# A change to a kernel

A Trainium2 kernel in Tile for eight cores. Each change is traced through the code before it is run; then its result is given, and at the end why.

## The inputs

From the reference program:

~~~python
D_MODEL = 1024
BATCH = 1
SEQ = 256
DEPTH = 2
CHUNK = 64
Q_BLOCK = 128
HEAD_DIM = 64
A_Q_HEADS = D_MODEL // (2 * HEAD_DIM)
A_KV_HEADS = A_Q_HEADS // 4
WINDOW = 128
WINDOW_CHUNKS = WINDOW // CHUNK
B_HEADS = D_MODEL // (2 * HEAD_DIM)
C_HEADS = D_MODEL // HEAD_DIM
MEM_LEN = 256
MEM_HEADS = 4
MEM_HEAD_DIM = D_MODEL // MEM_HEADS
D_FF = 256 * ((8 * D_MODEL // 3 + 255) // 256)
N_EXPERTS = 8
TOP_K = 2
D_EXPERT = 7 * D_MODEL // 2
N_EVEN = (DEPTH + 1) // 2
N_ODD = DEPTH // 2
ALPHA = (2.0 * DEPTH) ** 0.25
BETA = (8.0 * DEPTH) ** -0.25
LN_EPS = 1e-5
FORGET_BIAS_INIT = 3.0
AB_SPLITS = (A_Q_HEADS * HEAD_DIM, A_KV_HEADS * HEAD_DIM, A_KV_HEADS * HEAD_DIM,
             B_HEADS * HEAD_DIM, B_HEADS * HEAD_DIM, B_HEADS * HEAD_DIM)
AB_IN = sum(AB_SPLITS)
AB_OUT = (A_Q_HEADS + B_HEADS) * HEAD_DIM
C_SPLITS = (C_HEADS * HEAD_DIM, C_HEADS * HEAD_DIM, C_HEADS * HEAD_DIM, C_HEADS)
C_IN = sum(C_SPLITS)
C_OUT = C_HEADS * HEAD_DIM
def setup_float32(seed: int = 0) -> dict:
    key = jax.random.key(0)
    ks = jax.random.split(key, 20)
    def nrm(k, shape, scale):
        return jax.random.normal(k, shape, jnp.float32) * scale
    d_inv = D_MODEL ** -0.5
    return {
        "x": nrm(ks[0], (BATCH, SEQ, D_MODEL), 1.0),
        "mem": nrm(ks[1], (BATCH, MEM_LEN, D_MODEL), 1.0),
        "ln_g": 1.0 + nrm(ks[2], (DEPTH, 3, D_MODEL), 0.02),
        "ln_b": nrm(ks[3], (DEPTH, 3, D_MODEL), 0.02),
        "mem_wq": nrm(ks[4], (DEPTH, D_MODEL, D_MODEL), d_inv),
        "mem_wkv": nrm(ks[5], (DEPTH, D_MODEL, 2 * D_MODEL), d_inv),
        "mem_wo": nrm(ks[6], (DEPTH, D_MODEL, D_MODEL), d_inv * BETA),
        "ab_w_in": nrm(ks[7], (N_EVEN, D_MODEL, AB_IN), d_inv),
        "ab_sinks": nrm(ks[8], (N_EVEN, A_Q_HEADS), 1.0),
        "ab_w_out": nrm(ks[9], (N_EVEN, AB_OUT, D_MODEL), AB_OUT ** -0.5 * BETA),
        "c_w_in": nrm(ks[10], (N_ODD, D_MODEL, C_IN), d_inv),
        "c_b_f": FORGET_BIAS_INIT + nrm(ks[11], (N_ODD, C_HEADS), 0.1),
        "c_w_out": nrm(ks[12], (N_ODD, C_OUT, D_MODEL), C_OUT ** -0.5 * BETA),
        "ffn_w_gate": nrm(ks[13], (N_EVEN, D_MODEL, D_FF), d_inv),
        "ffn_w_up": nrm(ks[14], (N_EVEN, D_MODEL, D_FF), d_inv),
        "ffn_w_down": nrm(ks[15], (N_EVEN, D_FF, D_MODEL), D_FF ** -0.5 * BETA),
        "moe_router": nrm(ks[16], (N_ODD, D_MODEL, N_EXPERTS), d_inv),
        "moe_w_gate": nrm(ks[17], (N_ODD, N_EXPERTS, D_MODEL, D_EXPERT), d_inv),
        "moe_w_up": nrm(ks[18], (N_ODD, N_EXPERTS, D_MODEL, D_EXPERT), d_inv),
        "moe_w_down": nrm(ks[19], (N_ODD, N_EXPERTS, D_EXPERT, D_MODEL), D_EXPERT ** -0.5 * BETA),
    }
def setup_float32(seed=0):
    import zlib
    import numpy as np
    out = dict(_drawn_inputs(seed))
    spreads = {}
    factors = {'ab_sinks': 7.991, 'c_b_f': 44.04}
    for name, (base, spread) in spreads.items():
        noise = np.random.default_rng([zlib.crc32(name.encode()), seed]).standard_normal(out[name].shape)
        drawn = base * np.exp(spread * noise) if base else spread * noise
        out[name] = __import__('jax').numpy.asarray(drawn.astype(out[name].dtype))
    for name, factor in factors.items():
        out[name] = (out[name] * factor).astype(out[name].dtype)
    return out
def setup_inputs():
    return {k: jnp.asarray(v).astype(jnp.bfloat16) for k, v in setup_float32(0).items()}
~~~

## The kernel

This version passes the check below.

~~~python
from contextlib import ExitStack
import numpy as np
import concourse.bass as bass
from concourse import mybir
ALL8 = ("core_a", "core_b", "hbm")
G8 = [list(range(8))]
BF = mybir.dt.bfloat16
F32 = mybir.dt.float32
I32 = mybir.dt.int32
U32 = mybir.dt.uint32
ACT = mybir.ActivationFunctionType
ALU = mybir.AluOpType
AX = mybir.AxisListType
ALPHA = 4.0 ** 0.25
EPS = 1e-5
NEG = -1.0e30
def input_shard_spec():
    return {
        "mem_wo": (None, None, ALL8),
        "ab_w_out": (None, None, ALL8),
        "ffn_w_gate": (None, None, ALL8),
        "ffn_w_up": (None, None, ALL8),
        "ffn_w_down": (None, ALL8, None),
        "moe_w_gate": (None, ALL8, None, None),
        "moe_w_up": (None, ALL8, None, None),
        "moe_w_down": (None, ALL8, None, None),
    }
def _np_bf16(a):
    import ml_dtypes
    return np.ascontiguousarray(a.astype(ml_dtypes.bfloat16))
def _const_tables():
    i = np.arange(128)
    smask = np.where(i[:, None] >= i[None, :], NEG, 0.0)
    cmask = np.where(i[None, :] > i[:, None], NEG, 0.0)
    ntri = np.where(i[:, None] >= i[None, :], -1.0, 0.0)
    zero = np.zeros((128, 128))
    rtri = np.where(i[:, None] < i[None, :], 1.0, 0.0)
    iota = np.broadcast_to(np.arange(128.0)[None, :], (128, 128))
    cst = np.concatenate([smask, zero, smask, cmask, zero, cmask, ntri, rtri, iota], axis=1)
    bias = np.full((8, 128, 384), NEG)
    for h in range(8):
        slope = 2.0 ** (-(h + 1.0))
        for q in range(256):
            c, qi = divmod(q, 64)
            for kc in (c - 1, c):
                if kc < 0:
                    continue
                k = np.arange(kc * 64, kc * 64 + 64)
                kj = k - (c - 1) * 64
                v = -slope * np.abs(qi + 64 - kj)
                off = 0 if q < 128 else 128
                bias[h, q % 128, off + k] = v
    return _np_bf16(cst), _np_bf16(bias)
O_SM, O_CM, O_NT, O_RT, O_IO = 0, 384, 768, 896, 1024
N_CST = 1152
NSEM = 23
def kernel(tc, ins, outs):
    nc = tc.nc
    out = outs[0]
    cst_np, bias_np = _const_tables()
    cst_d = nc.inline_tensor(cst_np, name="k_cst")
    id_d = nc.inline_tensor(_np_bf16(np.eye(128)), name="k_id")
    bias_d = nc.inline_tensor(bias_np, name="k_bias")
    e8_d = nc.inline_tensor(np.broadcast_to(np.arange(8, dtype=np.float32)[None, :], (32, 8)).copy(), name="k_e8")
    pid_s = nc.sync.partition_id()
    pid_v = nc.vector.partition_id()
    pid_t = nc.tensor.partition_id()
    SLOTS = 128
    V, S, P, T = nc.vector, nc.scalar, nc.gpsimd, nc.tensor
    def bc(ap, shape):
        return ap.to_broadcast(shape)
    es = ExitStack()
    cp = es.enter_context(tc.sbuf_pool(name="cp", bufs=1))
    wk = es.enter_context(tc.sbuf_pool(name="wk", bufs=1))
    pp = es.enter_context(tc.psum_pool(name="pp", bufs=8))
    def bank(dt=F32, name="pb"):
        return pp.tile([128, 512 if dt == F32 else 1024], dt, name=name, tag="bank")
    EXPLN, SILU = "natural_log_exp_and_others", "silu_and_others"
    ET = mybir.EngineType
    es.enter_context(tc.manual_schedule(engines={ET.PE, ET.Activation, ET.DVE, ET.SP}))
    nc.scalar.preload_act_table_set(EXPLN)
    ident_t = cp.tile([128, 128], BF, name="ident")
    ident = ident_t[:]
    cst = cp.tile([128, N_CST], BF, name="cst")
    abias = cp.tile([128, 384], BF, name="abias")
    ones = cp.tile([128, 128], BF, name="ones")
    nones = cp.tile([128, 128], BF, name="nones")
    lnones = cp.tile([128, 128], BF, name="lnones")
    zeros = cp.tile([128, 512], BF, name="zeros")
    of32 = cp.tile([33, 1], F32, name="of32")
    gb = cp.tile([128, 96], F32, name="gb")
    X = [cp.tile([128, 2048], BF, name="xb%d" % i) for i in range(4)]
    M = [cp.tile([128, 8, 32], BF, name="mx%d" % i) for i in range(2)]
    cmbg = cp.tile([128, 2, 8], BF, name="cmbg")
    pd = cp.tile([128, 2, 8, 4, 32], BF, name="pd")
    def v_o(x):
        return x[:].rearrange("p (r f) -> p r f", r=8)
    def v_rs(x, hf):
        return x[:, hf * 1024:hf * 1024 + 1024].rearrange("p (r c t) -> p r c t", r=8, c=4)
    def v_row(x):
        return x[:].rearrange("p (a d) -> p a d", a=2)
    ar = es.enter_context(tc.sbuf_pool(name="ar", bufs=1))
    def at(kb, shape, name):
        return ar.tile(shape, BF, name=name, offset=int(kb * 1024))
    xrow = [at(2 * i, [128, 1024], "xrow%d" % i) for i in range(2)]
    xT = at(4, [128, 8, 256], "xT")
    win = [at(8 + 2 * i, [128, 8, 128], "win%d" % i) for i in range(3)]
    mrow = [at(24 + 2 * i, [128, 1024], "mrow%d" % i) for i in range(2)]
    mT = at(36, [128, 8, 256], "mT")
    wkv = [(at(14, [128, 8, 256], "wk0"), at(18, [128, 8, 256], "wv0")), (at(40, [128, 8, 256], "wk1"), at(44, [128, 8, 256], "wv1"))]
    wq = [at(28, [128, 8, 256], "wq0"), at(96, [128, 8, 256], "wq1")]
    wo = [at(32, [128, 4, 2, 128], "wo0"), at(100, [128, 4, 2, 128], "wo1")]
    KT = [at(144 + i, [128, 2, 256], "KT%d" % i) for i in range(2)]
    VM = [at(146 + i, [128, 2, 256], "VM%d" % i) for i in range(2)]
    wout = [at(48, [128, 8, 128], "wout0"), at(102, [128, 8, 1024], "wout1")]
    fg = at(72, [128, 8, 352], "fg")
    fu = at(77.5, [128, 8, 352], "fu")
    fd = at(83, [128, 3, 1024], "fd")
    cw = [at(89 + 2 * i, [128, 8, 128], "cw%d" % i) for i in range(3)]
    cwf = at(95, [128, 8, 64], "cwf")
    ld = nc.sync.dma_start
    ld(out=ident_t[:], in_=id_d[:, :])
    for i in range(2):
        ld(out=xrow[i][:], in_=ins["x"][0, i * 128:(i + 1) * 128])
    W = ins["ab_w_in"][0].rearrange("(k p) n -> p k n", p=128)
    for i, (b, sh) in enumerate(((0, 1), (768, 1), (512, 4), (1280, 1), (640, 4), (1792, 1))):
        if i == 4:
            ld(out=cst[:], in_=cst_d[:, :])
            ld(out=abias[:], in_=bias_d[bass.ds(pid_s, 1), :, :].rearrange("a p f -> p (a f)"))
        col = (pid_s // 4) * 64 + b if sh == 4 else pid_s * 64 + b
        ld(out=win[i // 2][:, :, (i % 2) * 64:(i % 2) * 64 + 64], in_=W[:, :, bass.ds(col, 64)])
    sk = cp.tile([128, 1], BF, name="sk")
    ld(out=sk[:], in_=ins["ab_sinks"][0:1, bass.ds(pid_s, 1)].to_broadcast([128, 1]))
    lnr = cp.tile([96, 128], BF, name="lnr")
    ld(out=lnr[0:48, :], in_=ins["ln_g"].rearrange("i l (c p) -> (i l c) p", p=128))
    ld(out=lnr[48:96, :], in_=ins["ln_b"].rearrange("i l (c p) -> (i l c) p", p=128))
    hq = pid_s // 2
    bulk = []
    def add(out_, in_, us=0.8):
        bulk.append((us, lambda: ld(out=out_, in_=in_)))
    def add_k(t, src, n, us):
        st = t.shape[1] // n
        for q in range(n):
            add(t[:, q * st:(q + 1) * st], src[:, q * st:(q + 1) * st], us)
    def add_kv(l):
        kv = ins["mem_wkv"][l].rearrange("(k p) n -> p k n", p=128)
        add_k(wkv[l][0], kv[:, :, bass.ds(hq * 256, 256)], 2, 0.8)
        add_k(wkv[l][1], kv[:, :, bass.ds(hq * 256 + 1024, 256)], 2, 0.8)
    def add_qo(l):
        add_k(wq[l], ins["mem_wq"][l].rearrange("(k p) n -> p k n", p=128)[:, :, bass.ds(hq * 256, 256)], 2, 0.8)
        add(wo[l][:], ins["mem_wo"][l].rearrange("(h p j) n -> p h j n", h=4, j=2))
    for i in range(2):
        add(mrow[i][:], ins["mem"][0, i * 128:(i + 1) * 128])
    add_kv(0)
    W0 = ins["ab_w_out"][0]
    add(wout[0][0:64], W0[0:512].rearrange("(r p) n -> p r n", p=64))
    add(wout[0][64:128], W0[512:1024].rearrange("(r p) n -> p r n", p=64))
    n_w0 = sum(b[0] for b in bulk)
    add_qo(0)
    for t, w in ((fg, "ffn_w_gate"), (fu, "ffn_w_up")):
        add_k(t, ins[w][0].rearrange("(k p) n -> p k n", p=128), 4, 0.55)
    Wd = ins["ffn_w_down"][0]
    add_k(fd[:, 0:2], Wd[0:256].rearrange("(k p) n -> p k n", p=128), 2, 0.8)
    add(fd[0:96, 2], Wd[256:352], 0.6)
    add_kv(1)
    NB = 7
    wgb, wub, wdb = [], [], []
    place = [120, 48, 0, 24, 72, 96, 120]
    def add_block(b):
        f0, o = b * 512, place[b]
        wg_ = at(o, [128, 8, 512], "wg%d" % b)
        wu_ = at(o + 8, [128, 8, 512], "wu%d" % b)
        wd_ = at(o + 16, [128, 4, 1024], "wd%d" % b)
        wgb.append(wg_)
        wub.append(wu_)
        wdb.append(wd_)
        for t, w in ((wg_, "moe_w_gate"), (wu_, "moe_w_up")):
            src = ins[w][0, 0].rearrange("(k p) f -> p k f", p=128)
            add_k(t, src[:, :, f0:f0 + 512], 4, 0.8)
        src = ins["moe_w_down"][0, 0, f0:f0 + 512].rearrange("(k p) n -> p k n", p=128)
        add_k(wd_, src, 4, 0.8)
    cwf2 = cp.tile([128, 8, 2], BF, name="cwf2")
    bfr = cp.tile([33, 1], BF, name="bfr")
    rtb = cp.tile([128, 8, 8], BF, name="rtb")
    e8 = cp.tile([32, 8], F32, name="e8")
    def add_l1():
        W = ins["c_w_in"][0].rearrange("(k p) n -> p k n", p=128)
        add(cwf2[:], W[:, :, bass.ds(pid_s * 2 + 3072, 2)], 0.45)
        for i in range(3):
            add_k(cw[i], W[:, :, bass.ds(pid_s * 128 + 1024 * i, 128)], 2, 0.73)
        add(bfr[0:1, :], ins["c_b_f"][0:1, bass.ds(pid_s * 2, 1)], 0.1)
        add(bfr[32:33, :], ins["c_b_f"][0:1, bass.ds(pid_s * 2 + 1, 1)], 0.1)
        src = ins["c_w_out"][0].rearrange("(r p) n -> p r n", p=128)
        add_k(wout[1], src, 8, 0.8)
        add_qo(1)
        add(rtb[:], ins["moe_router"][0].rearrange("(k p) e -> p k e", p=128), 0.45)
        add(e8[:], e8_d[:, :], 0.1)
    add_block(0)
    add_l1()
    for b in range(1, NB):
        add_block(b)
    def pump(us, gate=None):
        while bulk and us > 0.3:
            t, f = bulk.pop(0)
            us -= t
            d = f()
            if gate is not None:
                tc.add_manual_dep(d.ins, gate.ins.name, mybir.DependencyInfo(mybir.DependencyClass.Sync, mybir.DependencyReason.DATA), reason="pace")
    V.memset(zeros[:], 0.0)
    V.memset(ones[:], 1.0)
    V.memset(nones[:], -1.0)
    V.memset(lnones[:], 1.0 / 1024.0)
    V.memset(of32[:], 1.0)
    V.memset(bfr[:], 0.0)
    P.memset(cwf[:], 0.0)
    skf = cp.tile([128, 1], F32, name="skf")
    pump(n_w0)
    xall = [t[:] for t in X] + [t[:] for t in M] + [cmbg[:]]
    coll = tc.collective(replica_groups=G8, sems=NSEM, shared_outs=xall)
    cc = coll.__enter__()
    sems = list(cc.sems)
    def exch(dst, src, **pat):
        s = sems.pop(0)
        inc = cc.remote_dma_broadcast_einops(dst, src, remote_sem=s, **pat)
        cc.wait_inc(s, inc, acquire=[dst])
    def a2a(dst, src):
        exch(dst[:], src[:], rearrange="R p S t -> S p R t")
    def gather_h(x, hb):
        for hf in range(2):
            exch(v_rs(x, hf), hb[:, hf * 4:hf * 4 + 4], repeat="R p c t -> S p R c t")
    def h_of(x):
        return lambda k: v_rs(x, k // 4)[:, :, k % 4, :]
    def gather_o(x, o):
        exch(v_o(x), o[:], repeat="R p f -> S p R f")
    def redscat(x, hf):
        exch(v_rs(x, hf), pd[:, hf], rearrange="R p S c t -> S p R c t")
    def warm(n):
        if n:
            pw = bank(name="pwarm")
            for _ in range(n):
                T.matmul(pw[:], zeros[:, 0:128], zeros[:], start=True, stop=True)
    def transposes(src_of, dst_of, rows, name):
        pa_, pb_ = bank(BF, name + "a"), bank(BF, name + "b")
        for k in range(8):
            b_, i_ = (pa_, k) if k < 5 else (pb_, k - 5)
            T.transpose(b_[0:rows, i_ * 128:(i_ + 1) * 128], src_of(k), ident)
        g = V.tensor_copy(dst_of(0, 5), pa_[0:rows, 0:640].rearrange("p (k t) -> p k t", k=5))
        S.copy(dst_of(5, 8), pb_[0:rows, 0:384].rearrange("p (k t) -> p k t", k=3))
        return g
    W_A2A, W_AG, W_LN1, W_LN2 = 3, 6, 3, 9
    warm(5)
    for j in range(2):
        transposes(lambda k: xrow[j][:, k * 128:(k + 1) * 128], lambda a, b: xT[:, a:b, j * 128:(j + 1) * 128], 128, "pxT")
    def g_of(i, l):
        o = (i * 3 + l) * 8
        return gb[:, o:o + 8]
    def b_of(i, l):
        o = 48 + (i * 3 + l) * 8
        return gb[:, o:o + 8]
    def layer_norm(hres, mix, i, l, want_f32=True, fill_pe=None, table=None, send=None, after_sq=None, wl=(0, 0)):
        sh = [128, 8, 32]
        g, b = g_of(i, l), b_of(i, l)
        r = wk.tile(sh, F32, name="ln_r", tag="k1", bufs=6)
        V.scalar_tensor_tensor(r[:], hres[:], ALPHA, mix, ALU.mult, ALU.add)
        rr = wk.tile(sh, BF, name="ln_rr", tag="k1", bufs=6)
        V.tensor_copy(rr[:], r[:])
        rq = wk.tile(sh, BF, name="ln_rq", tag="k1", bufs=6)
        S.square(rq[:], r[:])
        if after_sq:
            after_sq()
        warm(wl[0])
        pm, pq_ = bank(name="pmean"), bank(name="psq")
        for t_, x_ in ((pm, rr), (pq_, rq)):
            for c in range(8):
                T.matmul(t_[:, 0:32], lnones[:], x_[:, c, :], start=(c == 0), stop=(c == 7))
        fp_ = fill_pe[0]() if fill_pe else None
        warm(wl[1])
        mq = wk.tile([128, 32], F32, name="ln_mq")
        V.tensor_copy(mq[:], pm[:, 0:32])
        m2 = wk.tile([128, 32], F32, name="ln_m2")
        S.square(m2[:], mq[:])
        y = wk.tile(sh, F32, name="ln_y", tag="k1", bufs=6)
        V.tensor_sub(y[:], r[:], bc(mq[:].unsqueeze(1), sh))
        var = wk.tile([128, 32], F32, name="ln_var")
        V.tensor_sub(var[:], pq_[:, 0:32], m2[:])
        V.tensor_scalar(var[:], var[:], 0.0, EPS, ALU.max, ALU.add)
        S.activation(var[:], var[:], ACT.Ln)
        rstd = wk.tile([128, 32], F32, name="ln_rstd")
        S.activation(rstd[:], var[:], ACT.Exp, scale=-0.5)
        V.tensor_mul(y[:], y[:], bc(g.unsqueeze(2), sh))
        V.tensor_mul(y[:], y[:], bc(rstd[:].unsqueeze(1), sh))
        hb = wk.tile(sh, BF, name="hb", tag="k1", bufs=6)
        gate = V.tensor_add(hb[:], y[:], bc(b.unsqueeze(2), sh))
        if table:
            nc.scalar.preload_act_table_set(table)
        if send:
            send(hb, gate)
        h = None
        if want_f32:
            h = wk.tile(sh, F32, name="hres", bufs=2)
            V.tensor_add(h[:], y[:], bc(b.unsqueeze(2), sh))
        if fill_pe:
            fill_pe[1](fp_)
        return h, hb, gate
    def col_proj(w_of, rhs_of, mx, npump, filler=None):
        ps = bank(name="pproj")
        for r in range(8):
            T.matmul(ps[:, 0:256], w_of(r), rhs_of(r), start=(r == 0), stop=(r == 7))
        mo = wk.tile([128, 8, 32], BF, name="mo", tag="h", bufs=8)
        g = V.tensor_copy(mo[:].rearrange("p s t -> p (s t)"), ps[:, 0:256])
        a2a(mx, mo)
        pump(npump, g)
        if filler is not None:
            filler()
        return mx[:]
    def mem_t():
        for i in range(2):
            transposes(lambda k: mrow[i][:, k * 128:(k + 1) * 128], lambda a, b: mT[:, a:b, i * 128:(i + 1) * 128], 128, "pmT")
    def mem_k(l):
        ps = bank(name="pmk")
        for jc in range(2):
            for k in range(8):
                T.matmul(ps[:, jc * 256:jc * 256 + 256], wkv[l][0][:, k, jc * 128:jc * 128 + 128], mT[:, k, :], start=(k == 0), stop=(k == 7))
        return ps
    def mem_k_out(l, ps):
        S.mul(KT[l][:].rearrange("p j m -> p (j m)"), ps[:], 1.0 / 16.0)
    def mem_v(l):
        ps = bank(name="pmv")
        for mi in range(2):
            for k in range(8):
                T.matmul(ps[:, mi * 256:mi * 256 + 256], mT[:, k, mi * 128:mi * 128 + 128], wkv[l][1][:, k, :], start=(k == 0), stop=(k == 7))
        return ps
    def mem_v_out(l, ps):
        V.tensor_copy(VM[l][:].rearrange("p j m -> p (j m)"), ps[:])
    pgu = []
    s4 = (pid_t % 2) * 4
    def mem_attn(l, xh, xo, mx, np2, np3):
        hv = h_of(xh)
        pq = bank(name="pmq")
        for jc in range(2):
            for k in range(8):
                T.matmul(pq[:, jc * 128:jc * 128 + 128], wq[l][:, k, jc * 128:jc * 128 + 128], hv(k)[:, bass.ds(s4, 4), :], start=(k == 0), stop=(k == 7))
        qm = wk.tile([128, 256], BF, name="ma_q", tag="h", bufs=8)
        V.tensor_copy(qm[:], pq[:, 0:256])
        warm(1)
        ps = bank(name="pms")
        for jc in range(2):
            T.matmul(ps[:, 0:256], qm[:, jc * 128:jc * 128 + 128], KT[l][:, jc, :], start=(jc == 0), stop=(jc == 1))
        nm = wk.tile([128, 1], F32, name="ma_nm")
        V.tensor_reduce(nm[:], ps[:, 0:256], AX.X, ALU.max, negate=True)
        p = wk.tile([128, 256], BF, name="ma_p", tag="h", bufs=8)
        sm = wk.tile([128, 1], F32, name="ma_s")
        S.activation(p[:], ps[:, 0:256], ACT.Exp, bias=nm[:, 0:1], accum_out=sm[:])
        V.reciprocal(sm[:], sm[:])
        V.tensor_scalar_mul(p[:], p[:], sm[:, 0:1])
        warm(5)
        pt = bank(BF, "pmaT")
        for i in range(2):
            T.transpose(pt[:, i * 128:(i + 1) * 128], p[:, i * 128:(i + 1) * 128], ident)
        pT = wk.tile([128, 256], BF, name="ma_pT", tag="h", bufs=8)
        V.tensor_copy(pT[:], pt[:, 0:256])
        po = bank(name="pmo")
        for jc in range(2):
            for mi in range(2):
                T.matmul(po[:, jc * 128:jc * 128 + 128], VM[l][:, mi, jc::2], pT[:, mi * 128:mi * 128 + 128], start=(mi == 0), stop=(mi == 1))
        om = wk.tile([128, 256], BF, name="ma_o", tag="h", bufs=8)
        g = V.tensor_copy(om[:], po[:, 0:256])
        gather_o(xo, om)
        pump(np2, g)
        warm(9)
        if l == 1:
            for i in range(2):
                pgu.append((bank(name="pmg%d" % i), bank(name="pmu%d" % i)))
                for t_ in pgu[i]:
                    V.memset(t_[:], 0.0)
        ov = xo[:].rearrange("p (r j t) -> p r j t", r=8, j=2)
        return col_proj(lambda r: wo[l][:, r // 2, r % 2, :], lambda r: ov[:, (r // 2) * 2:(r // 2) * 2 + 2, r % 2, :], mx, np3)
    def rs_half(x, hf, ps=None):
        if ps is None:
            ps = bank(name="prs")
        for r in range(8):
            T.matmul(ps[:, hf * 128:hf * 128 + 128], ident, v_rs(x, hf)[:, r], start=(r == 0), stop=(r == 7))
        return ps
    def rs_view(ps):
        return ps[:, 0:256].rearrange("p (c t) -> p c t", c=8)
    warm(3)
    qT = wk.tile([128, 256], BF, name="qT", tag="h", bufs=8)
    kT = wk.tile([128, 256], BF, name="kT", tag="h", bufs=8)
    for half in range(2):
        if half:
            warm(2)
        pq = bank(name="pqk")
        for k in range(8):
            T.matmul(pq[:, 0:256], win[half][:, k, :], xT[:, k, :], start=(k == 0), stop=(k == 7))
        if half:
            V.tensor_copy(kT[:], pq[:, 0:256])
        else:
            S.mul(qT[:], pq[:, 0:256], 0.125)
    warm(3)
    pO = bank(name="pO")
    pz = bank(name="pz")
    pc = bank(name="pc")
    pa = bank(name="pa")
    pv = bank(name="pv")
    sm3 = cst[:, O_SM:O_SM + 384]
    T.matmul(pz[:, 0:384], ident, sm3, start=True, stop=False)
    T.matmul(pa[:, 0:384], ident, abias[:], start=True, stop=False)
    T.matmul(pc[:, 0:384], ident, sm3, start=True, stop=False)
    def sb_scores(t, last):
        T.matmul(t[:, 0:256], kT[64:128, 0:128], qT[64:128, 0:256], start=False, stop=False)
        T.matmul(t[:, 256:384], kT[64:128, 128:256], qT[64:128, 128:256], start=False, stop=last)
    sb_scores(pz, True)
    T.matmul(pa[:, 0:128], qT[0:64, 0:128], kT[0:64, 0:128], start=False, stop=False)
    T.matmul(pa[:, 128:384], qT[0:64, 128:256], kT[0:64, 0:256], start=False, stop=True)
    sb_scores(pc, False)
    ab = wk.tile([128, 384], F32, name="sb_ab", tag="s1", bufs=4)
    S.activation(ab[:], pz[:, 0:384], ACT.Abs)
    ee = wk.tile([128, 384], F32, name="sb_e", tag="s1", bufs=4)
    S.activation(ee[:], ab[:], ACT.Exp, scale=-1.0)
    ll = wk.tile([128, 384], F32, name="sb_l", tag="s1", bufs=4)
    S.activation(ll[:], ee[:], ACT.Ln, bias=1.0)
    V.tensor_copy(skf[:], sk[:])
    m = wk.tile([128, 2], F32, name="sm_m", bufs=2)
    nm = wk.tile([128, 2], F32, name="sm_nm", bufs=2)
    V.reduce_max(m[:, 0:1], pa[:, 0:128], axis=AX.X)
    V.reduce_max(m[:, 1:2], pa[:, 128:384], axis=AX.X)
    V.tensor_scalar(nm[:], m[:], skf[:, 0:1], -1.0, ALU.max, ALU.mult)
    for j in range(2):
        for k in range(8):
            T.matmul(pv[:, j * 128:(j + 1) * 128], xT[:, k, j * 128:(j + 1) * 128], win[2][:, k, :], start=(k == 0), stop=(k == 7))
    sp = wk.tile([128, 384], F32, name="sb_sp", tag="s1", bufs=4)
    V.scalar_tensor_tensor(sp[:], pz[:, 0:384], 0.0, ll[:], ALU.max, ALU.add)
    hi = wk.tile([128, 384], BF, name="sb_hi", tag="at", bufs=6)
    V.tensor_copy(hi[:], sp[:])
    lo = wk.tile([128, 384], BF, name="sb_lo", tag="at", bufs=6)
    V.tensor_sub(lo[:], sp[:], hi[:])
    p = wk.tile([128, 384], BF, name="sm_p", tag="at", bufs=6)
    sm = wk.tile([128, 2], F32, name="sm_s", bufs=2)
    e = wk.tile([128, 2], F32, name="sm_e")
    S.activation(e[:], nm[:], ACT.Exp, bias=skf[:, 0:1])
    S.activation(p[:, 0:128], pa[:, 0:128], ACT.Exp, bias=nm[:, 0:1], accum_out=sm[:, 0:1])
    S.activation(p[:, 128:384], pa[:, 128:384], ACT.Exp, bias=nm[:, 1:2], accum_out=sm[:, 1:2])
    ntri = cst[:, O_NT:O_NT + 128]
    for t in (hi, lo):
        T.matmul(pc[:, 0:384], ntri, t[:], start=False, stop=False)
        T.matmul(pc[:, 128:256], nones[:], t[:, 256:384], start=False, stop=(t is lo))
    v = wk.tile([128, 2, 128], BF, name="v", tag="h", bufs=8)
    S.copy(v[:].rearrange("p j n -> p (j n)"), pv[:, 0:256])
    aa = wk.tile([128, 384], BF, name="sb_a", tag="at", bufs=6)
    S.activation(aa[:], pc[:, 0:384], ACT.Exp)
    rd = wk.tile([128, 2], F32, name="sm_r", bufs=2)
    V.tensor_add(sm[:], sm[:], e[:])
    V.reciprocal(rd[:], sm[:])
    pn = wk.tile([128, 384], BF, name="sm_pn", tag="at", bufs=6)
    V.tensor_scalar_mul(pn[:, 0:128], p[:, 0:128], rd[:, 0:1])
    V.tensor_scalar_mul(pn[:, 128:384], p[:, 128:384], rd[:, 1:2])
    pt = bank(BF, "ppT")
    for i in range(3):
        T.transpose(pt[:, i * 128:(i + 1) * 128], pn[:, i * 128:(i + 1) * 128], ident)
    pT = wk.tile([128, 384], BF, name="sm_pT", tag="at", bufs=6)
    V.tensor_copy(pT[:], pt[:, 0:384])
    T.matmul(pO[64:128, 0:256], v[:, 0, 64:128], aa[:, 0:256], start=True, stop=False)
    T.matmul(pO[64:128, 128:256], v[:, 1, 64:128], aa[:, 256:384], start=False, stop=True)
    T.matmul(pO[0:64, 0:128], v[:, 0, 0:64], pT[:, 0:128], start=True, stop=True)
    T.matmul(pO[0:64, 128:256], v[:, 0, 0:64], pT[:, 128:256], start=True, stop=False)
    T.matmul(pO[0:64, 128:256], v[:, 1, 0:64], pT[:, 256:384], start=False, stop=True)
    oT = wk.tile([128, 256], BF, name="oT", tag="h", bufs=8)
    g = V.tensor_copy(oT[:], pO[:, 0:256])
    gather_o(X[0], oT)
    pump(2.9, g)
    hres = wk.tile([128, 8, 32], F32, name="hres", bufs=2)
    V.tensor_copy(hres[:], xT[:, :, bass.ds(pid_v * 32, 32)])
    ps = bank(BF, "plnT")
    T.transpose(ps[:, 0:96], lnr[:], ident[0:96, 0:96])
    V.tensor_copy(gb[:], ps[:, 0:96])
    mem_t()
    warm(4)
    k0 = []
    mix = col_proj(lambda r: wout[0][:, r, :], lambda r: v_o(X[0])[:, r, :], M[0], 3.9, lambda: k0.append(mem_k(0)))
    def sender(x, n):
        def f(hb, gate):
            gather_h(x, hb)
            pump(n, gate)
        return f
    h1, _, _ = layer_norm(hres, mix, 0, 0, wl=(0, 7), fill_pe=(lambda: mem_v(0), lambda ps: mem_v_out(0, ps)), send=sender(X[1], 5.5), after_sq=lambda: mem_k_out(0, k0[0]))
    mix = mem_attn(0, X[1], X[2], M[1], 2.2, 4.4)
    h2, _, _ = layer_norm(h1, mix, 0, 1, wl=(10, W_LN2 + 5), table=SILU, send=sender(X[3], 8.6))
    hv = h_of(X[3])
    av = wk.tile([128, 3, 256], BF, name="ffn_a", tag="r2k", bufs=2)
    for f in range(3):
        fp = 128 if f < 2 else 96
        pg = bank(name="pgu")
        for i, w in enumerate((fg, fu)):
            for k in range(8):
                T.matmul(pg[0:fp, i * 256:i * 256 + 256], w[:, k, f * 128:f * 128 + fp], hv(k), start=(k == 0), stop=(k == 7))
        sg = wk.tile([128, 256], F32, name="ffn_s", tag="s1", bufs=4)
        S.activation(sg[0:fp, :], pg[0:fp, 0:256], ACT.Silu)
        V.tensor_mul(av[0:fp, f, :], sg[0:fp, :], pg[0:fp, 256:512])
    pdn = {}
    def down(m, fs):
        if m not in pdn:
            pdn[m] = bank(name="pdn")
        dst = pdn[m][:, 0:256]
        for f in fs:
            fp = 128 if f < 2 else 96
            T.matmul(dst, fd[0:fp, f, m * 128:(m + 1) * 128], av[0:fp, f, :], start=(f == 0), stop=(f == 2))
        return dst
    for m in range(4):
        down(m, (0, 1))
    for m in range(8):
        src = down(m, (2,) if m < 4 else (0, 1, 2)).rearrange("p (s t) -> p s t", s=8)
        g = (V.tensor_copy if m % 2 else S.copy)(pd[:, m // 4, :, m % 4, :], src)
        if m % 4 == 3:
            redscat(X[0], m // 4)
            pump(5.8 if m == 7 else 0.8, g)
    nc.scalar.preload_act_table_set(EXPLN)
    prs = rs_half(X[0], 0)
    k1 = mem_k(1)
    rs_half(X[0], 1, prs)
    h3, _, _ = layer_norm(h2, rs_view(prs), 0, 2, wl=(W_LN1, 7), fill_pe=(lambda: mem_v(1), lambda ps: mem_v_out(1, ps)), send=sender(X[1], 11.2), after_sq=lambda: mem_k_out(1, k1))
    hv = h_of(X[1])
    V.tensor_copy(cwf[:, :, 0:1], cwf2[:, :, 0:1])
    V.tensor_copy(cwf[:, :, 32:33], cwf2[:, :, 1:2])
    bff = cp.tile([33, 1], F32, name="bff")
    V.tensor_copy(bff[:], bfr[:])
    pf = bank(name="pf")
    for k in range(8):
        T.matmul(pf[0:64, 0:256], cwf[:, k, :], hv(k), start=(k == 0), stop=(k == 7))
    yf = wk.tile([33, 256], F32, name="f_y", tag="s1", bufs=4)
    V.tensor_scalar_add(yf[:], pf[0:33, 0:256], bff[:, 0:1])
    fa = wk.tile([33, 256], F32, name="f_a", tag="s1", bufs=4)
    S.activation(fa[:], yf[:], ACT.Abs)
    fe = wk.tile([33, 256], F32, name="f_e", tag="s1", bufs=4)
    S.activation(fe[:], fa[:], ACT.Exp, scale=-1.0)
    fl = wk.tile([33, 256], F32, name="f_l", tag="s1", bufs=4)
    S.activation(fl[:], fe[:], ACT.Ln, bias=1.0)
    qT = wk.tile([128, 256], BF, name="qT", tag="h", bufs=8)
    kT = wk.tile([128, 256], BF, name="kT", tag="h", bufs=8)
    pqs = []
    for half in range(2):
        pq = bank(name="pqk")
        for k in range(8):
            T.matmul(pq[:, 0:256], cw[half][:, k, :], hv(k), start=(k == 0), stop=(k == 7))
        pqs.append(pq)
    S.mul(qT[:], pqs[0][:, 0:256], 0.125)
    nlf = wk.tile([33, 256], F32, name="f_n", tag="s2", bufs=2)
    V.scalar_tensor_tensor(nlf[:], yf[:], 0.0, fl[:], ALU.min, ALU.subtract)
    ncum = wk.tile([33, 256], F32, name="f_c", tag="s2", bufs=2)
    V.tensor_tensor_scan(ncum[:], bc(of32[0:33, 0:1], [33, 256]), nlf[:], 0.0, ALU.mult, ALU.subtract)
    V.tensor_copy(kT[:], pqs[1][:, 0:256])
    nch = wk.tile([33, 256], BF, name="f_h", tag="s2", bufs=2)
    V.tensor_copy(nch[:], ncum[:])
    ncl = wk.tile([33, 256], BF, name="f_lo")
    V.tensor_sub(ncl[:], ncum[:], nch[:])
    pO = bank(name="pO")
    pv = bank(name="pv")
    for k in range(8):
        T.matmul(pv[:, 0:256], cw[2][:, k, :], hv(k), start=(k == 0), stop=(k == 7))
    vT = wk.tile([128, 256], BF, name="vT", tag="h", bufs=8)
    S.copy(vT[:], pv[:, 0:256])
    pzs = [bank(name="pz"), bank(name="pz")]
    for h in range(2):
        T.matmul(pzs[h][:, 0:384], ident, cst[:, O_CM:O_CM + 384], start=True, stop=False)
    for h in range(2):
        lo_, hi_ = 64 * h, 64 * h + 64
        T.matmul(pzs[h][:, 0:128], qT[lo_:hi_, 0:128], kT[lo_:hi_, 0:128], start=False, stop=False)
        T.matmul(pzs[h][:, 128:384], qT[lo_:hi_, 128:256], kT[lo_:hi_, 0:256], start=False, stop=False)
    pv = bank(BF, "pvT")
    for j in range(2):
        T.transpose(pv[:, j * 128:(j + 1) * 128], vT[:, j * 128:(j + 1) * 128], ident)
    v = wk.tile([128, 2, 128], BF, name="v", tag="h", bufs=8)
    for h in range(2):
        for c_ in (nch, ncl):
            T.matmul(pzs[h][:, 0:128], ones[32 * h:32 * h + 1, :], c_[32 * h:32 * h + 1, 0:128], start=False, stop=False)
            T.matmul(pzs[h][:, 128:384], ones[32 * h:32 * h + 1, :], c_[32 * h:32 * h + 1, :], start=False, stop=(c_ is ncl))
    V.tensor_copy(v[:].rearrange("p j n -> p (j n)"), pv[:, 0:256])
    def fox_scores(h):
        pz = pzs[h]
        m = wk.tile([128, 2], F32, name="sm_m", bufs=2)
        V.reduce_max(m[:, 0:1], pz[:, 0:128], axis=AX.X)
        V.reduce_max(m[:, 1:2], pz[:, 128:384], axis=AX.X)
        nm = wk.tile([128, 2], F32, name="sm_nm", bufs=2)
        V.tensor_scalar_mul(nm[:], m[:], -1.0)
        p = wk.tile([128, 384], BF, name="sm_p", tag="at", bufs=6)
        sm = wk.tile([128, 2], F32, name="sm_s", bufs=2)
        S.activation(p[:, 0:128], pz[:, 0:128], ACT.Exp, bias=nm[:, 0:1], accum_out=sm[:, 0:1])
        S.activation(p[:, 128:384], pz[:, 128:384], ACT.Exp, bias=nm[:, 1:2], accum_out=sm[:, 1:2])
        return p, sm
    def fox_out(h, p, sm):
        rd = wk.tile([128, 2], F32, name="sm_r", bufs=2)
        V.reciprocal(rd[:], sm[:])
        pn = wk.tile([128, 384], BF, name="sm_pn", tag="at", bufs=6)
        V.tensor_scalar_mul(pn[:, 0:128], p[:, 0:128], rd[:, 0:1])
        V.tensor_scalar_mul(pn[:, 128:384], p[:, 128:384], rd[:, 1:2])
        pt = bank(BF, "ppT")
        for i in range(3):
            T.transpose(pt[:, i * 128:(i + 1) * 128], pn[:, i * 128:(i + 1) * 128], ident)
        pT = wk.tile([128, 384], BF, name="sm_pT", tag="at", bufs=6)
        (V.tensor_copy if h else S.copy)(pT[:], pt[:, 0:384])
        o = pO[64 * h:64 * h + 64]
        vh = v[:, :, 64 * h:64 * h + 64]
        T.matmul(o[:, 0:128], vh[:, 0], pT[:, 0:128], start=True, stop=True)
        T.matmul(o[:, 128:256], vh[:, 0], pT[:, 128:256], start=True, stop=False)
        T.matmul(o[:, 128:256], vh[:, 1], pT[:, 256:384], start=False, stop=True)
    s0 = fox_scores(0)
    s1 = fox_scores(1)
    fox_out(0, *s0)
    fox_out(1, *s1)
    oT = wk.tile([128, 256], BF, name="oT", tag="h", bufs=8)
    g = V.tensor_copy(oT[:], pO[:, 0:256])
    exch(M[0][:], oT[:].rearrange("p (s t) -> p s t", s=8), rearrange="R p S t -> S p R t")
    pump(5.8, g)
    warm(W_A2A)
    ps = bank(name="pproj")
    for m in range(8):
        for r in range(8):
            T.matmul(ps[:, m * 32:m * 32 + 32], wout[1][:, r, m * 128:(m + 1) * 128], M[0][:, r, :], start=(r == 0), stop=(r == 7))
    mix = ps[:, 0:256].rearrange("p (c t) -> p c t", c=8)
    h4, _, _ = layer_norm(h3, mix, 1, 0, wl=(W_LN1, W_LN2 + 5), send=sender(X[3], 5.8))
    rtf = cp.tile([128, 8, 8], F32, name="rtf")
    V.tensor_copy(rtf[:], rtb[:])
    mix = mem_attn(1, X[3], X[0], M[1], 2.4, 5.0)
    h5, h5b, g5 = layer_norm(h4, mix, 1, 1, wl=(10, W_LN2))
    row = wk.tile([32, 1024], BF, name="row", tag="r2k", bufs=2)
    g = transposes(lambda k: h5b[:, k, :], lambda a, b: row[:, a * 128:b * 128].rearrange("p (k t) -> p k t", k=b - a), 32, "prow")
    exch(v_row(X[1]), row[:], repeat="R (a t) d -> S (R t) a d", sizes={"a": 2, "t": 16})
    plg = bank(name="plg")
    for k in range(8):
        T.matmul(plg[0:32, 0:8], h5[:, k, :], rtf[:, k, :], start=(k == 0), stop=(k == 7))
    mx = wk.tile([32, 8], F32, name="mx")
    mi = wk.tile([32, 8], U32, name="mi")
    lg = wk.tile([32, 8], F32, name="lg")
    V.tensor_copy(lg[:], plg[0:32, 0:8])
    V.max(mx[:], lg[:])
    V.max_index(mi[:], mx[:], lg[:])
    dd = wk.tile([32, 2], F32, name="dd")
    V.tensor_sub(dd[:, 0:1], mx[:, 1:2], mx[:, 0:1])
    S.activation(dd[:, 1:2], dd[:, 0:1], ACT.Exp)
    nc.scalar.preload_act_table_set(SILU)
    mif = wk.tile([32, 8], F32, name="mif")
    V.tensor_copy(mif[:], mi[:])
    oh = wk.tile([32, 2, 8], F32, name="oh")
    for i in range(2):
        V.tensor_scalar(oh[:, i, :], e8[:], mif[:, i:i + 1], None, ALU.is_equal)
    g2 = wk.tile([32, 2], F32, name="g2")
    V.tensor_scalar_add(g2[:, 0:1], dd[:, 1:2], 1.0)
    V.reciprocal(g2[:, 1:2], g2[:, 0:1])
    cmb = wk.tile([32, 8], F32, name="cmb")
    V.scalar_tensor_tensor(cmb[:], oh[:, 1, :], dd[:, 1:2], oh[:, 0, :], ALU.mult, ALU.add)
    cmbb = wk.tile([32, 8], BF, name="cmbb")
    g = V.tensor_scalar_mul(cmbb[:], cmb[:], g2[:, 1:2])
    exch(cmbg[:], cmbb[:], repeat="R (a t) e -> S (R t) a e", sizes={"a": 2, "t": 16})
    pump(1e6, g)
    rowall = v_row(X[1])
    mine = cmbg[:, :, bass.ds(pid_v, 1)].rearrange("p a e -> p (a e)")
    mskb = wk.tile([128, 2], BF, name="mskb")
    V.tensor_scalar(mskb[:], mine, 0.0, None, ALU.is_gt)
    msk = wk.tile([128, 2], F32, name="msk")
    V.tensor_scalar(msk[:], mine, 0.0, None, ALU.is_gt)
    warm(11)
    pr = bank(name="prank")
    T.matmul(pr[:, 0:2], cst[:, O_RT:O_RT + 128], mskb[:], start=True, stop=False)
    T.matmul(pr[:, 1:2], ones[:], mskb[:, 0:1], start=False, stop=True)
    T.matmul(pr[:, 4:5], ones[:], mskb[:, 0:1], start=True, stop=False)
    T.matmul(pr[:, 4:5], ones[:], mskb[:, 1:2], start=False, stop=True)
    cmbs = wk.tile([128, 2], F32, name="cmbs")
    V.tensor_copy(cmbs[:], mine)
    rank = wk.tile([128, 4], F32, name="rank")
    V.tensor_copy(rank[:, 0:2], pr[:, 0:2])
    cnti = wk.tile([1, 3], I32, name="cnti")
    cntf = wk.tile([1, 3], F32, name="cntf")
    V.tensor_scalar(cntf[:, 0:1], pr[0:1, 4:5], -float(SLOTS), 0.0, ALU.add, ALU.max)
    V.tensor_scalar(cntf[:, 1:2], pr[0:1, 4:5], 1.0, float(SLOTS), ALU.max, ALU.min)
    V.tensor_scalar(cntf[:, 2:3], cntf[:, 0:1], 1.0, None, ALU.max)
    iota = cst[:, O_IO:O_IO + 128]
    loads = {}
    def moe_pass(sb, weights):
        Sg = wk.tile([128, 2, 128], BF, name="Sg", tag="h", bufs=8)
        Sc = wk.tile([128, 2, 128], BF, name="Sc", tag="h", bufs=8)
        if sb:
            V.tensor_scalar_add(rank[:, 0:2], rank[:, 0:2], -float(SLOTS))
        for a in range(2):
            V.tensor_scalar(Sg[:, a, 0:SLOTS], iota[:, 0:SLOTS], rank[:, a:a + 1], msk[:, a:a + 1], ALU.is_equal, ALU.mult)
        if sb == 0:
            V.tensor_copy(cnti[:], cntf[:])
        py = [bank(name="py0"), bank(name="py1")]
        for q in range(2):
            T.matmul(py[q][:], zeros[:, 0:128], zeros[:], start=True, stop=False, skip_group_check=True)
        xg = wk.tile([128, 8, 128], BF, name="xg", tag="r2k", bufs=2)
        for q in range(2):
            ps = bank(name="pxg")
            for k in range(4):
                kk = q * 4 + k
                for a in range(2):
                    T.matmul(ps[:, k * 128:(k + 1) * 128], rowall[:, a, kk * 128:(kk + 1) * 128], Sg[:, a, :], start=(a == 0), stop=(a == 1))
            (V.tensor_copy if q else S.copy)(xg[:, q * 4:q * 4 + 4, :].rearrange("p k t -> p (k t)"), ps[:])
        reg = nc.tensor.value_load(cnti[0:1, 1 + sb:2 + sb], min_val=1, max_val=SLOTS)
        shreg = nc.tensor.shape_register(0)
        nc.tensor.move_shape([shreg], [[(1, reg)]])
        if sb == 0:
            loads["more"] = nc.values_load_multi_w_load_instructions(cnti[0:1, 0:1], min_val=0, max_val=128)[1][0]
        def dyn(ap):
            return ap.shape_from_register(shreg)
        def block_down(b, wd_, ma):
            for m in range(8):
                for f in range(4):
                    T.matmul(dyn(py[m // 4][:, (m % 4) * 128:(m % 4) * 128 + 128]), wd_[:, f, m * 128:(m + 1) * 128], dyn(ma[:, f * 128:(f + 1) * 128]), start=False, stop=(b == NB - 1 and f == 3), skip_group_check=True)
        last = None
        for b in range(NB):
            pg, pu = pgu[b % 2]
            wg_, wu_, wd_ = weights(b)
            for ps, w in ((pg, wg_), (pu, wu_)):
                for f in range(4):
                    for k in range(8):
                        T.matmul(dyn(ps[:, f * 128:(f + 1) * 128]), w[:, k, f * 128:(f + 1) * 128], dyn(xg[:, k, :]), start=(k == 0), stop=(k == 7))
            sg = wk.tile([128, 512], F32, name="moe_s", tag="s1", bufs=4)
            S.activation(sg[:], pg[:], ACT.Silu)
            ma = wk.tile([128, 512], BF, name="moe_a", tag="k1", bufs=6)
            V.tensor_mul(ma[:], sg[:], pu[:])
            if last is not None:
                block_down(b - 1, *last)
            last = (wd_, ma)
            if b == 1:
                for a in range(2):
                    V.tensor_scalar(Sc[:, a, 0:SLOTS], iota[:, 0:SLOTS], rank[:, a:a + 1], cmbs[:, a:a + 1], ALU.is_equal, ALU.mult)
                pst = bank(BF, "pScT")
                for a in range(2):
                    T.transpose(pst[:, a * 128:(a + 1) * 128], Sc[:, a, :], ident)
                ScT = wk.tile([128, 8, 2, 16], BF, name="ScT", tag="h", bufs=8)
                for a in range(2):
                    V.tensor_copy(ScT[:, :, a, :], pst[:, a * 128:(a + 1) * 128].rearrange("p (r t) -> p r t", r=8))
        block_down(NB - 1, *last)
        nc.scalar.preload_act_table_set(EXPLN)
        ysbs, yrs = [], []
        for q in range(2):
            ysb = wk.tile([128, 4, 128], BF, name="ysb", tag="k1", bufs=6)
            (V.tensor_copy if q else S.copy)(ysb[:].rearrange("p k t -> p (k t)"), py[q][:])
            ysbs.append(ysb)
        for q in range(2):
            pyt = bank(BF, "pyT")
            for m in range(4):
                T.transpose(pyt[:, m * 128:(m + 1) * 128], ysbs[q][:, m, :], ident)
            yr = wk.tile([128, 512], BF, name="yr", tag="k1", bufs=6)
            (V.tensor_copy if q else S.copy)(yr[:], pyt[:, 0:512])
            yrs.append(yr)
        for q in range(2):
            for mp in range(2):
                ps = bank(name="psc")
                for mi_ in range(2):
                    m = mp * 2 + mi_
                    T.matmul(ps[:, mi_ * 256:mi_ * 256 + 256], yrs[q][:, m * 128:(m + 1) * 128], ScT[:].rearrange("p r a t -> p (r a t)"), start=True, stop=True)
                src = ps[:].rearrange("p (m s t) -> p m s t", m=2, s=8)
                dst = pd[:, q, :, mp * 2:mp * 2 + 2, :].rearrange("p s m t -> p m s t")
                if sb:
                    V.tensor_add(dst, dst, src)
                else:
                    (V.tensor_copy if mp else S.copy)(dst, src)
    moe_pass(0, lambda b: (wgb[b], wub[b], wdb[b]))
    def again(b):
        t = (wgb[4 + b % 3], wub[4 + b % 3], wdb[4 + b % 3])
        for t_, w in zip(t[0:2], ("moe_w_gate", "moe_w_up")):
            ld(out=t_[:], in_=ins[w][0, 0].rearrange("(k p) f -> p k f", p=128)[:, :, b * 512:b * 512 + 512])
        ld(out=t[2][:], in_=ins["moe_w_down"][0, 0, b * 512:b * 512 + 512].rearrange("(k p) n -> p k n", p=128))
        return t
    with tc.If(loads["more"] > 0):
        moe_pass(1, again)
    for q in range(2):
        redscat(X[2], q)
    warm(3)
    prs = rs_half(X[2], 0)
    rs_half(X[2], 1, prs)
    _, h6b, _ = layer_norm(h5, rs_view(prs), 1, 2, want_f32=False, wl=(W_LN1, W_LN2))
    orow = wk.tile([32, 1024], BF, name="orow", tag="r2k", bufs=2)
    transposes(lambda k: h6b[:, k, :], lambda a, b: orow[:, a * 128:b * 128].rearrange("p (k t) -> p k t", k=b - a), 32, "pout")
    outall = v_row(X[3])
    exch(outall, orow[:], repeat="R (a t) d -> S (R t) a d", sizes={"a": 2, "t": 16})
    for a in range(2):
        nc.sync.dma_start(out=out[0].rearrange("(r a t) d -> a r t d", r=8, a=2)[a], in_=outall[:, a, :])
    coll.__exit__(None, None, None)
    es.close()
~~~

## The check

Each version is built for the chip and then run in the instruction-level simulator with its race detector on. The run must end, and the outputs must be finite and agree with the reference within bounds. A version can fail by a data race, a semaphore race, a deadlock, NaN or inf, wrong values, a read of memory that it has not written, or a refusal by the build. The simulator fills memory that was never written with NaN and refuses most reads of bytes that still belong to an earlier tile. Tile gives a tile its slot at its first write; tiles of one tag take their slots in the order in which the code first writes them, while other ready work may be reordered; a deadlock over slots is found when the kernel is built.

## Change 1, to the kernel above

~~~diff
--- before.py
+++ after.py
@@ -65,7 +65,7 @@
     pid_s = nc.sync.partition_id()
     pid_v = nc.vector.partition_id()
     pid_t = nc.tensor.partition_id()
-    SLOTS = 128
+    SLOTS = 48
     V, S, P, T = nc.vector, nc.scalar, nc.gpsimd, nc.tensor
     def bc(ap, shape):
         return ap.to_broadcast(shape)
~~~

### Trace

1. One hunk: `SLOTS = 128` becomes `SLOTS = 48`. The name is used in `cntf[:, 0:1]` and `cntf[:, 1:2]`, in the `Sg[:, a, 0:SLOTS]` and `Sc[:, a, 0:SLOTS]` writes, in the rank shift `-float(SLOTS)`, and in `max_val=SLOTS` of the register load. The tiles touched are `Sg` and `Sc` (tag "h", 8 slots), `rank`, `cntf` and `cnti`. No tile shape, PSUM bank or semaphore changes.

2. Counts. For an expert with n tokens, `cntf[0] = max(n - 48, 0)`, `cntf[1] = min(max(n,1),48)` and `cntf[2] = max(cntf[0],1)`. With n = 64 (256 tokens times 2 over 8 experts, the mean) these are 16, 48 and 16. The first register load has range 1..48 and holds 48. `loads["more"]` is 16, so `with tc.If(loads["more"] > 0)` is taken on such a core, where formerly it needed n above 128. The numbers are in range at the mean.

3. Rank shift. In pass 1 `rank[:, 0:2]` has 48 subtracted. Tokens of rank 0..47 turn negative and match no entry of `iota[:, 0:48]`; ranks 48..95 match 0..47. Could a token be lost? Two passes cover 96 tokens, where 128 slots covered all 256. A core with n above 96 would drop tokens and load a register above `max_val=48`. The router's counts are not printed, so this stays possible only.

4. Writes of `Sg`, pass 0. `Sg` is `[128, 2, 128]` BF, 512 bytes per partition. For a = 0 the write is `Sg[:, 0, 0:48]`, bytes 0..95; for a = 1 it is `Sg[:, 1, 0:48]`, bytes 256..351. Total 192 of 512 bytes. Bytes 96..255 and 352..511 get nothing: no memset of `Sg` stands in `moe_pass`, and its only writer is that loop.

5. Does any reader reach the unwritten columns? The gather matmul is `T.matmul(ps[:, k * 128:(k + 1) * 128], rowall[:, a, kk * 128:(kk + 1) * 128], Sg[:, a, :], ...)`. The moving operand is all 128 columns, a static slice; `dyn` is not applied there. First trip q = 0, k = 0, a = 0 reads bytes 0..255 of `Sg`, of which 96..255 are unwritten under this name. The middle trip q = 1, k = 0, a = 1 reads 256..511, with 352..511 unwritten. The last, q = 1, k = 3, a = 1, does the same.

6. What lies in those bytes? Tag "h" tiles first written before `Sg`: `qT`, `kT`, `v`, `oT`, `mo` (5), `qm`, `p`, `pT`, `om`, `mo` of `mem_attn(0)` (10), `qT`, `kT`, `vT`, `v`, `oT` (15), then five more in `mem_attn(1)` (20). `Sg` is the twenty-first over 8 slots, so its slot has held an earlier 512-byte tile whichever one is granted. The bytes in columns 48..127 therefore belong to an earlier tile, which the simulator refuses to let the matmul read. Were it allowed, they would be stale bf16 finite values instead.

7. Could the dynamic shape hide it? `dyn(xg[:, k, :])` limits the expert matmuls to at most 48 columns, so garbage columns of `xg` would not be consumed by them. That comes after the gather, and the copy of `ps[:]` into `xg` also takes all 512 columns. The refused read is upstream of the limit.

8. `Sc` has the same pattern: `Sc[:, a, 0:SLOTS]` is written at b == 1, then `T.transpose(pst[:, a * 128:(a + 1) * 128], Sc[:, a, :], ident)` reads all 128 columns. The stale columns become rows 48..127 of `ScT`, which the combining matmul contracts against `yrs`, whose rows 48..127 come from the zeroed `py` columns. The product is harmless only for finite bytes. It comes later than step 5.

9. Orders and legality. `V.tensor_scalar` on 48 bf16 columns is legal for VectorE and starts at an element-aligned address. The 80 skipped columns change no wait: the matmul still depends on the two writes of `Sg`, but no wait can supply bytes never written. Pass 1 repeats the partial writes with fresh `Sg` and `Sc` tiles.

10. Ranking. The `Sg` read in the gather matmul occurs in pass 0 on every core, whatever the routing, and ahead of everything else suspected. Lost tokens for n above 96 depend on data and come later. The forecast is a refused read of bytes still belonging to an earlier tile, at the first gather matmul of `moe_pass(0, ...)`.

Verdict before the run: it reads memory that it has not written, or goes out of bounds (chance of passing: 3 in 100).

### Result

The version read memory that it had not written, or went out of bounds.

~~~text
concourse.bass_interp.WorkerFailure: Worker process crashed during simulation: 1 (exit code 1), 2 (exit code 1), 3 (exit code 1), 4 (exit code 1), 5 (exit code 1), 6 (exit code 1), 7 (exit code 1), 8 (exit code 1)
Worker 1 raised RuntimeError: Attempt to read data for sbuf tensor Sg_1486 (id: 215) accessed memory that's potentially conflicting with
- vT_994 (line 559, id: 154)
(The other workers' errors are in this exception's `raised`, and on stderr.)
~~~

## Trying a fix

Steps 4 to 6 found it: `Sg_1486` is refused because columns 48..127 hold bytes of `vT_994`. Step 8 names the same slip in `Sc`. Both writes need all 128 columns; a full-width pass 1 can then also take step 3's larger counts, if `max_val` becomes 128.

~~~diff
--- before.py
+++ after.py
@@ -681,5 +681,5 @@
             V.tensor_scalar_add(rank[:, 0:2], rank[:, 0:2], -float(SLOTS))
         for a in range(2):
-            V.tensor_scalar(Sg[:, a, 0:SLOTS], iota[:, 0:SLOTS], rank[:, a:a + 1], msk[:, a:a + 1], ALU.is_equal, ALU.mult)
+            V.tensor_scalar(Sg[:, a, :], iota, rank[:, a:a + 1], msk[:, a:a + 1], ALU.is_equal, ALU.mult)
         if sb == 0:
             V.tensor_copy(cnti[:], cntf[:])
@@ -695,5 +695,5 @@
                     T.matmul(ps[:, k * 128:(k + 1) * 128], rowall[:, a, kk * 128:(kk + 1) * 128], Sg[:, a, :], start=(a == 0), stop=(a == 1))
             (V.tensor_copy if q else S.copy)(xg[:, q * 4:q * 4 + 4, :].rearrange("p k t -> p (k t)"), ps[:])
-        reg = nc.tensor.value_load(cnti[0:1, 1 + sb:2 + sb], min_val=1, max_val=SLOTS)
+        reg = nc.tensor.value_load(cnti[0:1, 1 + sb:2 + sb], min_val=1, max_val=128)
         shreg = nc.tensor.shape_register(0)
         nc.tensor.move_shape([shreg], [[(1, reg)]])
@@ -723,5 +723,5 @@
             if b == 1:
                 for a in range(2):
-                    V.tensor_scalar(Sc[:, a, 0:SLOTS], iota[:, 0:SLOTS], rank[:, a:a + 1], cmbs[:, a:a + 1], ALU.is_equal, ALU.mult)
+                    V.tensor_scalar(Sc[:, a, :], iota, rank[:, a:a + 1], cmbs[:, a:a + 1], ALU.is_equal, ALU.mult)
                 pst = bank(BF, "pScT")
                 for a in range(2):
~~~

Every column read is now written. In pass 0, ranks from 48 up fill extra columns, but the expert matmuls stop at 48 and the zeroed `py` columns cancel the extra `ScT` rows. Pass 1 takes ranks 48..175, so up to 176 tokens per expert are covered. The main risk is the `If` body, now likely to run with its weight reloads and accumulation into `pd`; it may hide a second fault. A pass is likely. Chance of passing: 82 in 100.

The patched version passed the check.

The run confirms that full-width writes of `Sg` and `Sc` cure the refused read; the patched version was not run on a chip. `SLOTS = 48` stays. "Both writes need all 128 columns" is too strong: a memset of columns 48..127 would also define them. No run tested the `Sc` or `max_val` hunk alone. Coverage falls from 256 tokens to 176; above that `cntf[:, 2:3]`, which has no `ALU.min`, passes 128.

## Why change 1 failed

The rule comes from the stated check: a tile that takes over a slot owns only the bytes written under its own name, and most reads of the rest are refused. In the kernel before the change `0:SLOTS` spanned all 128 columns.

For the reported read, in pass 0, only the checker objects, by the code: the stale values are finite bf16 and the extra `xg` columns lie outside `dyn`. At the `Sc` read the extra `ScT` rows meet zeros from the cleared `py`. In pass 1 the same holds only up to 96 tokens; above that the register passes 48, and the expert matmuls would take in stale columns.

The trace in hindsight. The forecast was right. Steps 4 and 5 decided it, and step 6's count holds: the slot of the 21st tile, taken in turn, is that of the 13th. The result settles that the read is refused at `Sg`; all eight workers crashed, though only worker 1's error is printed.

Step 8's `Sc` read was not reached; the patched version writes `Sc` whole. Step 3's loss above 96 rests on counts that are not printed. The patched version moves that limit to 176, because its pass 1 takes ranks 48..175, and its pass does not show how many tokens any expert had.

To carry over. When a constant that bounds a tile's write shrinks, check every reader of that tile for a slice wider than the write, such as `Sg[:, a, :]`: in a reused slot the unwritten rest still belongs to an earlier tile, and in a fresh slot it is the simulator's NaN.
